# A change to a kernel

A Trainium2 kernel in raw Bass. Each change is traced through the code before it is run; then its result is given, and at the end why.

## The inputs

From the reference program:

~~~python
D_MODEL = 1024
BATCH = 1
SEQ = 256
DEPTH = 1
MEM_LEN = 256
MLA_NOPE = 128
MLA_ROPE = 64
MLA_V = 128
MLA_HEADS = D_MODEL // MLA_V
MLA_KV_RANK = 256
GLA_HEADS = 4
GLA_DK = D_MODEL // 2 // GLA_HEADS
GLA_DV = D_MODEL // GLA_HEADS
GLA_GATE_RANK = 16
GLA_GATE_NORMALIZER = 16.0
GLA_CHUNK = 64
MEM_HEADS = 4
MEM_DQK = 64
MEM_DV = D_MODEL // MEM_HEADS
N_BRANCHES = 3
D_FF = 4 * D_MODEL
ATTN_BLOCK = 128
ROPE_THETA = 10000.0
EPS = 1e-6
IN_SPLITS = (
    MLA_HEADS * (MLA_NOPE + MLA_ROPE),
    MLA_KV_RANK,
    MLA_ROPE,
    GLA_HEADS * GLA_DK,
    GLA_HEADS * GLA_DK,
    GLA_HEADS * GLA_DV,
    GLA_GATE_RANK,
    GLA_HEADS * GLA_DV,
    MEM_HEADS * MEM_DQK,
    N_BRANCHES * D_MODEL,
)
D_IN = sum(IN_SPLITS)
GRID_W = 64
CTX_LEN = 256
HEAD_DIM = 64
A_HEADS = 8
A_KV_HEADS = 2
A_GROUPS = A_HEADS // A_KV_HEADS
B_HEADS = 8
B_KV_HEADS = 2
B_GROUPS = B_HEADS // B_KV_HEADS
WINDOW = 128
BLOCK = 128
D_FF_2 = 2816
CONV_WIDTH = 3
LN_EPS = 1e-5
N_MOD = 6
def setup_inputs(seed=0):
    out = dict(first_inputs(seed))
    for name, value in second_inputs(seed + 1).items():
        if name != "x":
            out[name + "_2"] = value
    return out
def setup_inputs(seed=0):
    import zlib
    import numpy as np
    out = dict(_drawn_inputs(seed))
    spreads = {}
    factors = {'g_mix': 4.041,
     'b_gate': 8.0,
     'g_ckv': 8.0,
     'g_q_nope': 8.0,
     'g_k_nope': 8.0,
     'g_q_rope': 8.0,
     'g_k_rope': 8.0,
     'b_gla_gate': 8.0,
     'g_gla_out': 8.0,
     'g_mem': 8.0,
     'g_q_mem': 8.0,
     'g_k_mem': 8.0,
     'g_ffn': 3.334,
     'ctx_2': 8.0,
     'c_ctx_2': 6.141,
     'b_mod_2': 5.738,
     'b_in_2': 8.0,
     'attn_sink_2': 8.0,
     'q_norm_g_2': 8.0,
     'k_norm_g_2': 8.0,
     'w_branch_b_2': 2.958,
     'ln1_b_2': 2.876,
     'conv_b_2': 8.0,
     'ln2_b_2': 2.85}
    for name, (base, spread) in spreads.items():
        noise = np.random.default_rng([zlib.crc32(name.encode()), seed]).standard_normal(out[name].shape)
        drawn = base * np.exp(spread * noise) if base else spread * noise
        out[name] = jnp.asarray(drawn.astype(out[name].dtype))
    for name, factor in factors.items():
        out[name] = (out[name] * factor).astype(out[name].dtype)
    return out
~~~

## The kernel

This version passes the check below. Parts that the changes do not touch are left out, as marked.

~~~python
from contextlib import ExitStack
import numpy as np
import concourse.bass as bass
import concourse.mybir as mybir
F32 = mybir.dt.float32
F32R = mybir.dt.float32r
I32 = mybir.dt.int32
I8 = mybir.dt.int8
ALU = mybir.AluOpType
ACT = mybir.ActivationFunctionType
AX = mybir.AxisListType
P = 128
D = 1024
SEQ = 256
T = SEQ // P
KT = D // P
NEG = -1e30
EPS = 1e-6
H_MLA, NOPE, ROPE, V_MLA, KV_RANK = 8, 128, 64, 128, 256
H_GLA, DK_GLA, DV_GLA, GATE_RANK = 4, 128, 256, 16
# ... lines 21 to 24 left out
COL = {}
for _name, _w in WIDTHS.items():
    COL[_name] = sum(WIDTHS[n] for n in list(WIDTHS)[:list(WIDTHS).index(_name)])
HEADS, KVH, HD = 8, 2, 64
# ... lines 29 to 36 left out
COLS = 512
# ... lines 38 to 41 left out
    def done(self, ins):
        self.n += 1
        ins.then_inc(self.sem, 1)
        self.eng.wait_ge(self.sem, self.n if self.i is None else self.n + self.per * self.i)
# ... lines 46 to 67 left out
class Plan:
    def __init__(self):
        self.no, self.unit, self.landed, self.cols = {}, {}, [], []
        loads = [0] * RING
        for i, (name, kts, per_unit) in enumerate(panels()):
            self.no[name], self.unit[name] = i, len(self.landed)
            for u in range(len(self.landed), len(self.landed) + kts // UNIT):
                loads[u % RING] += 16 * per_unit
                self.landed.append(loads[u % RING])
                self.cols.append(NARROW.get(name, COLS))
        self.units = len(self.landed)
    def bank(self, name):
        return self.no[name] % 2, self.no[name] // 2
# ... lines 81 to 111 stand in the diff
             + [f"gla.{s}.{t}" for s in range(1, 8) for t in range(T)]
             + [f"MLA.{i}" for i in range(H_MLA)] + [f"AB.{i}" for i in range(2 * HEADS * T)])
LT_ORDER = ["me", "h", "y", "hc", "h2", "x2", "oab", "ym", "x3"]
def hybrid_kernel(nc, a, out):
    ctx = ExitStack()
    with ctx:
        def sem(name):
            return ctx.enter_context(nc.semaphore(name))
        def sb(name, shape, dt=F32, scope=ctx):
            return scope.enter_context(nc.sbuf_tensor(name, shape, dt))
        acc = [ctx.enter_context(nc.psum_tensor(f"acc{i}", [P, T, COLS], F32)) for i in range(2)]
        tb = [ctx.enter_context(nc.psum_tensor(f"turned{i}", [P, COLS], F32)) for i in range(2)]
# ... lines 124 to 128 left out
        lta = [sb(f"lta_{n}", [P, KT, SEQ], F32R) for n in ("hi", "lo")]
        ident = sb("ident", [P, P])
# ... lines 131 to 134 left out
        modc = sb("modc", [P, 48])
# ... lines 136 to 144 left out
        work = sb("work", [P, T, D])
        stat = sb("stat", [P, 8, 16])
# ... lines 147 to 156 left out
        GAIN, at = {}, 0
# ... lines 158 to 175 left out
        gqT, gkT = ar(4096, H_GLA, SEQ), ar(5120, H_GLA, SEQ)
# ... lines 177 to 205 left out
        ltb = [sb(f"ltb_{n}", [P, KT, SEQ], F32R) for n in ("hi", "lo")]
        kvx = sb("kvx", [P, T, COLS])
# ... lines 208 to 212 left out
        qkv = sb("qkv", [P, T, 1536], F32, three)
        qT = [sb(f"qT_{b}", [P, HEADS // 2, SEQ], F32, three) for b in "ab"]
        kT = [sb(f"kT_{b}", [P, KVH, 2 * SEQ], F32, three) for b in "ab"]
        kdup = sb("kdup", [P, 4, T, KVH * 2 * HD], F32, three)
        gate2 = sb("gate2", [P, T, 2 * D], F32, three)
        oab = sb("oab", [P, T, D], F32, three)
        ym = work
# ... lines 220 to 234 left out
        t_free = [sem(f"turned_free{i}") for i in range(2)]
# ... lines 236 to 243 left out
        gate_in, gate_sig = sem("gate_in"), sem("gate_sigmoid")
# ... lines 245 to 250 left out
        def ev(name):
            if name not in once:
                once[name] = sem(name)
            return once[name]
# ... lines 255 to 404 left out
        def _(pe):
            pe.sem_inc(unit_used, RING)
            def unit(name, k, lhs, n=COLS, first_kt=None, i=None, per=0):
                u, (s, cnt) = PLAN.unit[name] + k, PLAN.bank(name)
                du, dc = (per * i, per // 8 * i) if i is not None else (0, 0)
                kt0 = UNIT * k if first_kt is None else first_kt
                last = k == units_of(name) - 1
                if k == 0:
                    pe.wait_ge(panel_out[s], cnt + 1 + dc)
                pe.wait_ge(split_ready, RING + u + 1 + du)
                for t in range(T):
                    for kk in range(UNIT):
                        tok = slice(t * P, (t + 1) * P)
                        pairs = [(1, whi), (0, whi), (0, wlo)]
                        for j, (part, w) in enumerate(pairs):
                            ins = pe.matmul(acc[s][:, t, 0:n], lhs[part][:, kt0 + kk, tok], w[:, u % RING, kk, 0:n],
                                            start=(k == 0 and kk == 0 and j == 0),
                                            stop=(last and kk == UNIT - 1 and j == 2))
                ins.then_inc(unit_used, 1)
# ... lines 424 to 428 left out
            def t_begin(name):
                b, k = T_USE[name]
                pe.wait_ge(t_free[b], k + 1)
                return tb[b], t_full[b]
            def turn_tokens(name, src, kts=KT, ready=None):
                for g in range(kts // 2):
                    if ready and g % 2 == 0:
                        pe.wait_ge(ev(ready), g // 2 + 1)
                    bank, full = t_begin(f"{name}.{g}" if kts > 2 else name)
                    for kk in range(2):
                        for t in range(T):
                            c = P * (2 * g + kk)
                            ins = pe.transpose(bank[:, 256 * kk + P * t:256 * kk + P * t + P],
                                               src[:, t, c:c + P], ident[:])
                    ins.then_inc(full, 1)
# ... lines 444 to 474 left out
            def mod_panel(c):
                bank, full = t_begin(f"mod.{c}")
                if c == 0:
                    pe.wait_ge(ev("sic_ready"), 1)
                pe.wait_ge(mod_free, 4 * c + 4)
                for k in range(KT // UNIT):
                    pe.wait_ge(mod_landed[k], 16 * (c + 1))
                    for kk in range(UNIT):
                        kt = UNIT * k + kk
                        ins = pe.matmul(bank[0:2, :], sic[:, kt:kt + KT + 1:KT], wm[:, k, kk],
                                        start=(kt == 0), stop=(kt == KT - 1))
                    ins.then_inc(mod_free if kt < KT - 1 else full, 1)
            def mod_turn(c):
                b, k = T_USE[f"mod.{c}"]
                pe.wait_ge(t_free[b], k + 2)
                bank, full = t_begin(f"modt.{c}")
                for j in range(4):
                    ins = pe.transpose(bank[:, 2 * j:2 * j + 2], modrow[:, P * j:P * j + P], ident[0:2, 0:2])
                ins.then_inc(full, 1)
            def lt_wait(name, g=3):
                pe.wait_ge(lt_ready, lt_done(name, g))
# ... lines 496 to 533 left out
            for name in ("mqT", "mkT"):
                b, k = T_USE[name]
                pe.wait_ge(t_free[b], k + 2)
# ... lines 537 to 548 left out
            def fill(names, first, n):
                for j in range(first, first + n):
                    unit(names[j // 4], j % 4, lta)
# ... lines 552 to 556 left out
            for g in ("gqT.0", "gqT.1", "gkT.0", "gkT.1"):
                b, k = T_USE[g]
                pe.wait_ge(t_free[b], k + 2)
            qg = ["Q1", "Q2", "G20", "G21"]
            for s in range(9):
# ... lines 562 to 564 left out
                if s == 1:
                    bank, full = s_begin("gla.off")
# ... lines 567 to 569 left out
                    ins.then_inc(full, 1)
                else:
                    for t in range(T):
                        bank, full = s_begin(f"gla.{max(s - 1, 0)}.{t}")
# ... lines 574 to 577 left out
                        ins.then_inc(full, 1)
# ... lines 579 to 587 left out
            for t in range(T):
                for g in range(2):
                    bank, full = t_begin(f"go.{2 * t + g}")
# ... lines 591 to 597 left out
                    ins.then_inc(full, 1)
            pe.wait_ge(ev("ckT_ready"), 1)
            for c in range(4):
                unit(f"UKV{c}", 0, ckT)
# ... lines 602 to 609 stand in the diff
                for j in range(2):
                    for t in range(T):
                        c = 192 * (2 * g + j)
                        ins = pe.transpose(bank[:, 256 * j + P * t:256 * j + P * t + P], q[:, t, c:c + P], ident[:])
                ins.then_inc(full, 1)
                unit("G11", g, lta)
            for g in range(2):
                bank, full = t_begin(f"qr.{g}")
# ... lines 618 to 621 left out
                ins.then_inc(full, 1)
            bank, full = t_begin("kp")
            for t in range(T):
                ins = pe.transpose(bank[:, P * t:P * t + P], kpe[:, t, :], ident[:])
            ins.then_inc(full, 1)
            pe.wait_ge(ev("k_normed"), 1)
            for g in range(4):
                bank, full = t_begin(f"kn.{g}")
# ... lines 630 to 633 left out
                ins.then_inc(full, 1)
            for g in ("kn.2", "kn.3"):
                b, k = T_USE[g]
                pe.wait_ge(t_free[b], k + 2)
# ... lines 638 to 645 left out
            def mla_values(h, bank, pT):
                for t in range(T):
                    for kt in range(t + 1):
                        ins = pe.matmul(bank[:, P * t:P * t + P], pT[:, P * (t + kt):P * (t + kt) + P],
# ... lines 650 to 664 stand in the diff
            def up_turn(c, i=None):
                pe.wait_ge(up_done, c + 1 + (2 * i if i is not None else 0))
                for g in range(2):
                    b, k = T_USE[f"WU{c}.{g}"]
                    pe.wait_ge(t_free[b], k + 1 + (2 * i if i is not None else 0))
# ... lines 670 to 685 left out
            for c in range(2):
                for k in range(D_FF // P // UNIT):
                    if c == 0 and k == 2:
                        up_turn(7)
                    if c == 0 and k % 2 == 0:
                        for g in range(2):
# ... lines 692 to 698 stand in the diff
            turn_tokens("x2", x)
# ... lines 700 to 734 stand in the diff
                br, h, t = ab_step(i)
                lane = slice(64 * (h % 2), 64 * (h % 2) + 64)
                return pe.matmul(bank[:, :], qT[br][lane, h // 2, P * t:P * t + P], kT[br][lane, h // GROUP, :],
                                 start=True, stop=True)
            def ab_values(i, bank, pT):
                br, h, t = ab_step(i)
                for kt in range(4):
                    v = qkv[:, kt, 768 * br + 640:768 * br + 768] if kt < 2 else \
                        kvx[:, kt - 2, 256 * br + 128:256 * br + 256]
# ... lines 744 to 763 stand in the diff
            def gate_rows(name):
                for g in range(2):
                    bank, full = t_begin(f"{name}.{g}")
                    pe.wait_ge(ev("ones_ready"), 1)
                    pe.wait_ge(ev(f"{name}_diag"), g + 1)
# ... lines 769 to 774 stand in the diff
            def conv_turn(c, i=None):
                s, k = PLAN.bank(f"UP{c}")
                pe.wait_ge(panel_out[s], k + 2 + (i if i is not None else 0))
                for g in range(2):
                    b, k = T_USE[f"UP{c}.{g}"]
                    pe.wait_ge(t_free[b], k + 1 + (2 * i if i is not None else 0))
# ... lines 781 to 803 left out
        def _(act):
# ... lines 805 to 813 left out
            def ahead(pos):
                while cursor[0] < min(pos + AHEAD, PLAN.units):
                    split(cursor[0])
                    cursor[0] += 1
            def panel_wait(name, du=0):
                act.wait_ge(unit_used, RING + last_unit(name) + 1 + du)
            def evac(name, dst, n=COLS, func=ACT.Copy):
                ahead(last_unit(name) + 1)
# ... lines 822 to 829 stand in the diff
                        .then_inc(lt_hi, 1)
            def sqrt(name, view):
                act.wait_ge(ev(f"{name}_var"), 1)
                act.activation(view, view, ACT.Sqrt).then_inc(ev(f"{name}_std"), 1)
            def t_out(name, dst, n=COLS, scale=1.0, parts=None):
                b, k = T_USE[name]
                act.wait_ge(t_full[b], k + 1)
                act.activation(dst, tb[b][0:(parts or P), 0:n], ACT.Copy, scale=scale).then_inc(t_free[b], 1)
            def attend(name, n, exps, at_scores, at_turn, blocks, after=None):
                def exp(i):
                    ahead(at_scores(i))
                    g = STEPS[name][0] + i
                    b, _ = S_USE[f"{name}.{i}"]
                    act.wait_ge(soft_ready, g + 1)
                    exps(i, g % 2, sc[b]).then_inc(s_free[b], 1)
                exp(0)
                for i in range(n):
                    if i + 1 < n:
                        exp(i + 1)
                    ahead(at_turn(i))
                    if i >= 2:
                        b, k = T_USE[f"{name}.O{i - 2}"]
                        act.wait_ge(t_full[b], k + 1)
                    t_out(f"{name}.PT{i}", probT[:, (STEPS[name][0] + i) % 2, 0:P * blocks], P * blocks)
                    if after:
                        after(i)
# ... lines 856 to 858 left out
            for k, src in enumerate((a["conv_w_2"][0], a["conv_w_2"][1], a["conv_w_2"][2], a["conv_b_2"])):
                act.dma_start(vrow[1 + k // 2][44 * (k % 2):44 * (k % 2) + 44, :],
                              src.rearrange("(r c) -> r c", c=P)).then_inc(ev("rows_landed"), 16)
# ... lines 862 to 953 left out
            act.wait_ge(t_free[b], k + 2)
# ... lines 955 to 982 left out
            u0 = PLAN.unit["G00"]
# ... lines 984 to 1003 left out
            def up_relu(c, i=None):
                s, _ = PLAN.bank(f"WU{c}")
                panel_wait(f"WU{c}", 8 * i if i is not None else 0)
                act.activation(up[c % 2][:], acc[s][:], ACT.Relu).then_inc(panel_out[s], 1)
            evac("WU0", up[0][:], func=ACT.Relu)
            u0 = PLAN.unit["WU1"]
# ... lines 1010 to 1022 left out
            ahead(PLAN.unit["WD0"] + 2)
            up_hi_of(7)
# ... lines 1025 to 1036 stand in the diff
                    act.activation(soft[:, slot, 6:7], GAIN["attn_sink_2"][:, h:h + 1], ACT.Exp,
                                   bias=soft[:, slot, 2:3])
# ... lines 1039 to 1054 stand in the diff
                evac(f"OUT{c}", work[:, :, COLS * c:COLS * c + COLS])
            sqrt("ln1", stat[:, 1, 4:6])
            ahead(PLAN.unit["UP0"])
            lt_act("x3", ltb)
            def conv_of(c, i=None):
                d = i if i is not None else 0
                act.wait_ge(ev("tap_ready"), c + 1 + 2 * d)
                for j in range(4):
                    b, k = T_USE[f"UP{c}.{j // 2}"]
                    act.wait_ge(t_full[b], k + 1 + 2 * d)
                    act.activation(conv[:, j], tb[b][:, 256 * (j % 2):256 * (j % 2) + 256], ACT.Identity,
                                   bias=tap[:, 3, j:j + 1], scale=tap[:, 1, j:j + 1]).then_inc(conv_lin, 1)
                b, k = T_USE[f"UP{c}.0"]
                act.wait_ge(t_free[b], k + 2 + 2 * d)
# ... lines 1069 to 1074 left out
            def upv_out(c, i=None):
                s, _ = PLAN.bank(f"UP{c}")
                panel_wait(f"UP{c}", 8 * i if i is not None else 0)
                act.copy(upv[c % 2][:], acc[s][:]).then_inc(panel_out[s], 1)
            evac("UP0", upv[0][:])
            u0 = PLAN.unit["UP1"]
# ... lines 1081 to 1099 left out
        def _(dve):
            order = Order(dve, dve_order)
            done = order.done
            for s in panel_out + t_free + s_free:
                dve.sem_inc(s, 1)
            dve.sem_inc(split_ready, RING)
            dve.sem_inc(mod_free, KT // UNIT)
            dve.sem_inc(bias_used, 2)
# ... lines 1108 to 1114 left out
            def ahead(pos):
                while cursor[0] < min(pos + AHEAD, PLAN.units):
                    split(cursor[0])
                    cursor[0] += 1
            def panel_wait(name):
                ahead(last_unit(name) + 1)
                dve.wait_ge(unit_used, RING + last_unit(name) + 1)
                return acc[PLAN.bank(name)[0]]
# ... lines 1123 to 1125 left out
            def frees(name, ins):
                s, k = PLAN.bank(name)
                ins.then_inc(panel_out[s], 1)
                dve.wait_ge(panel_out[s], k + 2)
            def biased(name, dst):
                p, n = panel_wait(name), n_gate[name]
                twice = (n // 2 + 1) + (1 if n % 2 == 0 and n >= n_gate["CX"] else 0)
                dve.wait_ge(bias_landed[n % 2], 16 * twice)
# ... lines 1134 to 1146 stand in the diff
                    dve.wait_ge(t_full[b], k + 1)
                    if scale is None:
                        ins = dve.tensor_copy(turn[:, g % 2], tb[b][:])
                    else:
                        for kk in range(2):
                            half, c = slice(256 * kk, 256 * kk + 256), 2 * g + kk
                            if shift is None:
                                ins = dve.tensor_scalar(turn[:, g % 2, half], tb[b][:, half], scale[:, c:c + 1], None,
                                                        ALU.mult)
                            else:
# ... lines 1157 to 1165 stand in the diff
                done(dve.tensor_tensor(scratch, src, src, ALU.mult))
                done(dve.tensor_reduce(dst, scratch, AX.X, ALU.add))
            def var(view, n, eps=EPS):
                return dve.tensor_scalar(view, view, 1.0 / n, eps, ALU.mult, ALU.add)
            def inverse(name, view):
                dve.wait_ge(ev(f"{name}_std"), 1)
                done(dve.reciprocal(view, view))
# ... lines 1173 to 1179 left out
            def mod_row(c):
                b, k = T_USE[f"mod.{c}"]
                dve.wait_ge(t_full[b], k + 1)
                dve.tensor_copy(modrow[:], tb[b][0:2, :]).then_inc(t_free[b], 1)
                dve.sem_inc(mod_free, 1)
            def mod_out(c):
                b, k = T_USE[f"modt.{c}"]
                dve.wait_ge(t_full[b], k + 1)
                m = tb[b][:, 0:8].rearrange("p (j e) -> p j e", e=2)
                if c < 4:
                    done(dve.tensor_tensor(modx[:, 4 * c:4 * c + 4], m[:, :, 1], col("b_mod_2", 4 * c, 4), ALU.add))
                dve.tensor_tensor(modc[:, 4 * c:4 * c + 4], m[:, :, 0], col("b_mod_2", 4 * c, 4), ALU.add)\
                    .then_inc(t_free[b], 1)
                dve.wait_ge(t_free[b], k + 2)
            def attend(name, n, maxima, sums, weigh, at_scores, at_turn, after=None):
# ... lines 1195 to 1201 left out
                for i in range(n + 1):
# ... lines 1203 to 1209 left out
                    if i >= 1:
                        b, k = T_USE[f"{name}.O{i - 1}"]
                        dve.wait_ge(t_full[b], k + 1)
                        weigh(i - 1, soft[:, (STEPS[name][0] + i - 1) % 2, 8:10], tb[b]).then_inc(t_free[b], 1)
# ... lines 1214 to 1224 left out
            for g, dst in enumerate((vcol[:], ccol[:, 0:2], ccol[:, 2:4])):
# ... lines 1226 to 1229 left out
                dve.tensor_copy(dst, src).then_inc(t_free[b], 1)
                dve.wait_ge(t_free[b], k + 2)
            dve.sem_inc(ev("vec_ready"), 1)
# ... lines 1233 to 1447 left out
            var(stat[:, 5, :], ROPE).then_inc(ev("qq_var"), 1)
            dve.sem_inc(ev("kk_free"), 1)
# ... lines 1450 to 1453 left out
            x1, x2 = ck[:, :, 256:288], ck[:, :, 288:320]
# ... lines 1455 to 1463 left out
            for t in range(T):
# ... lines 1465 to 1467 left out
                rope(y[:, :, 0:32], y[:, :, 32:64], x12[:, :, 0:32], x12[:, :, 32:], *ang,
                     work[:, t, 768:1024].rearrange("p (h c) -> p h c", c=32))
                ahead(PLAN.unit["G10"] + 2 + t)
            dve.sem_inc(ev("q_normed"), 1)
# ... lines 1472 to 1485 stand in the diff
            inverse("og", stat[:, 6, 0:8])
            for t in range(T):
# ... lines 1488 to 1505 left out
            u0 = PLAN.unit["G00"]
# ... lines 1507 to 1509 left out
            for g in (0, 1):
                b, k = T_USE[f"MLA.O{H_MLA - 1 - g}"]
                dve.wait_ge(t_free[b], k + 2)
            for c in range(2):
                part = slice(COLS * c, COLS * c + COLS)
# ... lines 1515 to 1521 stand in the diff
                p = panel_wait(name)
# ... lines 1523 to 1535 stand in the diff
                   .then_inc(ev("h2_scaled"), 1)
            biased("CX", kvx[:])
            lt_dve("h2", ltb, col("g_ffn", 0, 8))
# ... lines 1539 to 1542 left out
            def up_lo(c, i=None):
                for g in range(2):
                    b, _ = T_USE[f"WU{c}.{g}"]
# ... lines 1546 to 1548 left out
                    dve.tensor_tensor(lo.rearrange("p a b -> p (a b)"), tb[b][:],
                                      hi.bitcast(F32).rearrange("p a b -> p (a b)"), ALU.subtract)\
                        .then_inc(t_free[b], 1)
            ahead(PLAN.unit["WU1"])
            up_square(0)
            u0 = PLAN.unit["WU1"]
# ... lines 1555 to 1568 left out
            up_lo(7)
            for c in range(2):
# ... lines 1571 to 1593 stand in the diff
                ang = [rot[:, f, t, 32:64].rearrange("p (f c) -> p f c", f=2).unsqueeze(1).broadcast_to([P, n, 2, 16])
                       for f in (1, 0)]
                rope(quarter(dst, 0), quarter(dst, 1), quarter(src, 0), quarter(src, 1), *ang,
                     room[:, 0:32 * n].rearrange("p (h f c) -> p h f c", f=2, c=16))
# ... lines 1598 to 1631 stand in the diff
                br, h, t = ab_step(i)
                if br == 0:
# ... lines 1634 to 1641 left out
            def ab_sums(i, s):
# ... lines 1643 to 1645 left out
            def ab_weigh(i, r, bank):
                br, h, t = ab_step(i)
# ... lines 1648 to 1673 stand in the diff
                        b, k = T_USE[f"{name}.0"]
                        dve.wait_ge(t_full[b], k + 1)
# ... lines 1676 to 1678 left out
                    dve.sem_inc(ev(f"{name}_diag"), 1)
                for g in range(2):
                    part = slice(COLS * g, COLS * g + COLS)
# ... lines 1682 to 1686 left out
                    dve.sem_inc(t_free[b], 1)
                    done(dve.scalar_tensor_tensor(x[:, :, part], x[:, :, part], ALPHA, work[:, :, part], ALU.mult,
                                                  ALU.add))
            def layer_norm(name, each):
# ... lines 1691 to 1697 left out
                var(stat[:, 1, 4:6], D, LN_EPS).then_inc(ev(f"{name}_var"), 1)
                inverse(name, stat[:, 1, 4:6])
                dve.wait_ge(ev(f"{name}_landed"), 32)
                for t in range(T):
                    done(dve.scalar_tensor_tensor(x[:, t, :], x[:, t, :], stat[:, 1, 4 + t:5 + t], lnrow[:, 0], ALU.mult,
                                                  ALU.mult))
                    done(dve.tensor_tensor(x[:, t, :], x[:, t, :], lnrow[:, 1], ALU.add))
                    dve.sem_inc(ev(each), 1)
            ahead(PLAN.unit["UP0"])
            gated_residual("gate1", "OUT", 16)
            layer_norm("ln1", "x3_ready")
            dve.sem_inc(ev("ln1_done"), 1)
            lt_dve("x3", ltb, modc[:, 32:40], modc[:, 24:32])
# ... lines 1711 to 1714 left out
            def conv_taps(c, i=None):
                d = i if i is not None else 0
                for j in range(4):
                    b, _ = T_USE[f"UP{c}.{j // 2}"]
# ... lines 1719 to 1725 left out
                    if j % 2 == 1:
                        dve.sem_inc(t_free[b], 1)
# ... lines 1728 to 1730 left out
                dve.sem_inc(ev("conv_prod"), 1)
# ... lines 1732 to 1738 left out
            u0 = PLAN.unit["UP1"]
# ... lines 1740 to 1764 left out
def build(nc, shapes):
    views = {}
    for name in _INS:
        shape, dt = shapes[name]
# ... lines 1769 to 1780 left out
~~~

## The check

Each version is built for the chip and then run in the instruction-level simulator with its race detector on. The run must end, and the outputs must be finite and agree with the reference within bounds. A version can fail by a data race, a semaphore race, a deadlock, NaN or inf, wrong values, a read of memory that it has not written, or a refusal by the build. The simulator fills memory that was never written with NaN and refuses most reads of bytes that still belong to an earlier tile. The race detector takes semaphore waits and drains, with what follows from them, as order. Queue order serves between TensorE's matmuls and transposes, except in the row-tile case below; on another engine it does not order a compute instruction's write after an earlier compute instruction's read, whatever the distance. It also counts as data races, when nothing orders them, two engines on one PSUM bank and 32-partition quadrant, reads included; two matmuls from different row tiles of one tiling mode into one bank and quadrant; and two Pool instructions in which different Q7 cores both read or both write the same 16 partitions, the cores being counted from each operand's start partition. A wait on an engine's compute instruction covers its earlier compute instructions. Most reads of SBUF or PSUM bytes last written under another tensor's name are refused, padding included.

## Change 1, to the kernel above

~~~diff
--- before.py
+++ after.py
@@ -81,31 +81,34 @@
 PLAN = Plan()
 def uses(names, banks=2):
     return {n: (i % banks, i // banks) for i, n in enumerate(names)}
+AB_KEYS, AB_QUERIES, AB_OUT = 12, 13, 18
+def ab_units(i):
+    return (i + 1) // 2 if i <= 16 else 8 + i - 16 if i <= 24 else 16 + (min(i, 32) - 24 + 1) // 2
+IN_DONE, BA_DONE = (7, 15, 19, 23), (26, 30)
 def t_names():
     g = lambda n, k: [f"{n}.{i}" for i in range(k)]
     mod = lambda first, n: [f"{v}.{c}" for c in range(first, first + n) for v in ("mod", "modt")]
     out = g("vec", 3) + g("me", 4) + g("h", 4) + ["aT", "z.0", "z.1", "mqT", "mkT", "ck"]
     out += attention_t("MEM", H_MEM)
-    out += g("gqT", 2) + g("gkT", 2) + mod(0, 4) + g("go", 4) + ["mod.4", "modt.4", "mod.5", "modt.5"]
+    out += g("gqT", 2) + g("gkT", 2) + mod(0, 4) + g("go", 4) + mod(4, 1)
     out += ["qn.0", "qn.1", "qn.2", "qn.3", "qr.0", "qr.1", "kp"] + g("kn", 4)
     out += attention_t("MLA", H_MLA)
-    out += ["mod.6"] + g("y", 4) + ["modt.6", "mod.7"] + g("hc", 4) + ["modt.7"] + g("h2", 4)
+    out += ["mod.5"] + g("y", 4) + ["modt.5", "mod.6"] + g("hc", 4) + ["modt.6"] + g("h2", 4)
     out += [f"WU{c}.{i}" for c in range(8) for i in range(2)]
-    out += ["mod.8"] + g("x2", 4) + ["modt.8", "mod.9"] + g("kA", 2) + ["modt.9", "mod.10"] + g("qA", 2)
-    out += ["modt.10", "mod.11"] + g("kB", 2) + ["modt.11"] + g("qB", 2)
-    out += attention_t("AB", 2 * HEADS * T)
-    out += g("oab", 4) + g("ym", 4) + g("gate1", 2) + g("x3", 4)
+    out += ["mod.7"] + g("x2", 4) + ["modt.7"] + mod(8, 2) + g("kA", 2) + g("qA", 2)
+    out += attention_t("AB", 2 * HEADS * T, {AB_KEYS: g("kB", 2), AB_QUERIES: g("qB", 2), AB_OUT: g("oab", 4)[:2]})
+    out += g("oab", 4)[2:] + g("ym", 4) + mod(10, 2) + g("gate1", 2) + g("x3", 4)
     out += [f"UP{c}.{i}" for c in range(11) for i in range(2)]
     out += g("gate2", 2)
     return out
-def attention_t(name, n, extra=()):
+def attention_t(name, n, extra={}):
     out = []
     for i in range(n + 1):
         if i < n:
             out.append(f"{name}.PT{i}")
         if i >= 1:
             out.append(f"{name}.O{i - 1}")
-        out += extra[i:i + 1]
+        out += extra.get(i, [])
     return out
 T_USE = uses(t_names())
 S_USE = uses([f"MEM.{i}" for i in range(H_MEM)] + ["gla.0.0", "gla.0.1", "gla.off"]
@@ -602,8 +605,6 @@
             panel("G10", lta)
             mod_panel(4)
             mod_turn(4)
-            mod_panel(5)
-            mod_turn(5)
             pe.wait_ge(ev("q_normed"), 1)
             for g in range(4):
                 bank, full = t_begin(f"qn.{g}")
@@ -650,15 +651,15 @@
                                         kv[:, kt, 256 * h + P:256 * h + 2 * P], start=(kt == 0), stop=(kt == t))
                 return ins
             attend("MLA", H_MLA, mla_scores, 3, mla_values, lambda i: fill(["G00", "G01"], i, 1))
-            mod_panel(6)
+            mod_panel(5)
             turn_tokens("y", r_gla, ready="branches_mixed")
             panel("WO0", lta, new="y")
-            mod_turn(6)
+            mod_turn(5)
             panel("WO1", lta)
-            mod_panel(7)
+            mod_panel(6)
             pe.wait_ge(ev("ctx_landed"), 16)
             turn_tokens("hc", ar(8192, T, D))
-            mod_turn(7)
+            mod_turn(6)
             panel("CX", lta, new="hc")
             pe.wait_ge(ev("h2_scaled"), T)
             turn_tokens("h2", work)
@@ -692,7 +693,7 @@
                             b, n = T_USE[f"WU{k // 2}.{g}"]
                             pe.wait_ge(t_free[b], n + 2)
                     unit(f"WD{c}", k, ff)
-            mod_panel(8)
+            mod_panel(7)
             for s in range(2):
                 p, k = PLAN.bank(f"WD{s}")
                 pe.wait_ge(panel_out[p], k + 2)
@@ -700,35 +701,38 @@
             for c in range(3):
                 panel(f"IN{c}", lta, new="x2" if c == 0 else None)
                 if c == 0:
-                    mod_turn(8)
-            mod_panel(9)
-            for br, (kn, qn) in enumerate((("kA", "qA"), ("kB", "qB"))):
-                pe.wait_ge(ev(f"{kn}_normed"), 1)
+                    mod_turn(7)
+            for c in (8, 9):
+                mod_panel(c)
+                mod_turn(c)
+            def turn_keys(br):
+                name = ("kA", "kB")[br]
+                pe.wait_ge(ev(f"{name}_normed"), 1)
                 for g in range(KVH):
-                    bank, full = t_begin(f"{kn}.{g}")
+                    bank, full = t_begin(f"{name}.{g}")
                     for j in range(2):
                         for t in range(T):
                             ins = pe.transpose(bank[:, 256 * j + P * t:256 * j + P * t + P],
                                                kdup[:, 2 * br + j, t, P * g:P * g + P], ident[:])
                     ins.then_inc(full, 1)
-                mod_turn(9 + 2 * br)
-                if br == 0:
-                    mod_panel(10)
-                pe.wait_ge(ev(f"{qn}_normed"), 1)
+            def turn_queries(br):
+                name = ("qA", "qB")[br]
+                pe.wait_ge(ev(f"{name}_normed"), 1)
                 for g in range(2):
-                    bank, full = t_begin(f"{qn}.{g}")
+                    bank, full = t_begin(f"{name}.{g}")
                     for j in range(2):
                         for t in range(T):
                             c = 768 * br + P * (2 * g + j)
                             ins = pe.transpose(bank[:, 256 * j + P * t:256 * j + P * t + P],
                                                qkv[:, t, c:c + P], ident[:])
                     ins.then_inc(full, 1)
-                if br == 0:
-                    mod_turn(10)
-                    mod_panel(11)
-            for g in ("kA.0", "kA.1", "qA.0", "qA.1", "kB.0", "kB.1", "qB.0", "qB.1"):
-                b, k = T_USE[g]
-                pe.wait_ge(t_free[b], k + 2)
+            def turned(*names):
+                for g in names:
+                    b, k = T_USE[g]
+                    pe.wait_ge(t_free[b], k + 2)
+            turn_keys(0)
+            turn_queries(0)
+            turned("kA.0", "kA.1", "qA.0", "qA.1")
             def ab_step(i):
                 return i // (HEADS * T), i % (HEADS * T) // T, i % T
             def ab_scores(i, bank):
@@ -744,20 +748,40 @@
                     ins = pe.matmul(bank[:, 0:HD], pT[:, P * kt:P * kt + P], v[:, HD * (h // GROUP):][:, 0:HD],
                                     start=(kt == 0), stop=(kt == 3))
                 return ins
-            in2 = ["IN3", "IN4", "IN5", "IN6"]
-            attend("AB", 2 * HEADS * T, ab_scores, 4, ab_values,
-                   lambda i: fill(in2, i // 2, 1) if i % 2 == 0 else None)
-            b, k = T_USE[f"AB.O{2 * HEADS * T - 1}"]
-            pe.wait_ge(t_free[b], k + 2)
-            b, k = T_USE[f"AB.O{2 * HEADS * T - 2}"]
-            pe.wait_ge(t_free[b], k + 2)
-            turn_tokens("oab", oab)
-            lt_wait("oab", 1)
-            for name in ("BA0", "BA1", "BB0", "BB1"):
-                if name == "BB0":
-                    lt_wait("oab")
+            filled = ["IN3", "IN4", "IN5", "IN6"]
+            def ab_fill(i):
+                for j in range(ab_units(i), ab_units(i + 1)):
+                    if j < 16:
+                        unit(filled[j // 4], j % 4, lta)
+                        continue
+                    if j == 16:
+                        lt_wait("oab", 1)
+                    unit(f"BA{(j - 16) // 2}", j % 2, ltb, first_kt=2 * (j % 2))
+            def turn_out(first, last):
+                for g in range(first, last):
+                    bank, full = t_begin(f"oab.{g}")
+                    for kk in range(2):
+                        for t in range(T):
+                            c = P * (2 * g + kk)
+                            ins = pe.transpose(bank[:, 256 * kk + P * t:256 * kk + P * t + P], oab[:, t, c:c + P], ident[:])
+                    ins.then_inc(full, 1)
+            def ab_between(i):
+                if i == AB_KEYS:
+                    turn_keys(1)
+                elif i == AB_QUERIES:
+                    turn_queries(1)
+                elif i == AB_QUERIES + 1:
+                    turned("kB.0", "kB.1", "qB.0", "qB.1")
+                elif i == AB_OUT:
+                    turned("AB.O14", "AB.O15")
+                    turn_out(0, 2)
+            attend("AB", 2 * HEADS * T, ab_scores, 4, ab_values, ab_fill, after=ab_between)
+            turned(f"AB.O{2 * HEADS * T - 1}", f"AB.O{2 * HEADS * T - 2}")
+            turn_out(2, 4)
+            lt_wait("oab")
+            for name in ("BB0", "BB1"):
                 for k in range(2):
-                    unit(name, k, ltb, first_kt=2 * k + (4 if name[1] == "B" else 0))
+                    unit(name, k, ltb, first_kt=4 + 2 * k)
             turn_tokens("ym", ym, ready="ym_ready")
             panel("OUT0", lta, new="ym")
             panel("OUT1", lta)
@@ -769,6 +793,9 @@
                     for j in range(4):
                         ins = pe.matmul(bank[:, P * j:P * j + P], ones[:], diag[:, j, :], start=True, stop=True)
                     ins.then_inc(full, 1)
+            for c in (10, 11):
+                mod_panel(c)
+                mod_turn(c)
             gate_rows("gate1")
             pe.wait_ge(ev("x3_ready"), T)
             turn_tokens("x3", x)
@@ -822,8 +849,8 @@
                 panel_wait(name)
                 s, _ = PLAN.bank(name)
                 act.activation(dst, acc[s][:, :, 0:n], func).then_inc(panel_out[s], 1)
-            def lt_act(name, lt):
-                for g in range(4):
+            def lt_act(name, lt, groups=range(4)):
+                for g in groups:
                     b, k = T_USE[f"{name}.{g}"]
                     act.wait_ge(t_free[b], k + 2)
                     act.copy(lt[0][:, 2 * g:2 * g + 2, :].rearrange("p a b -> p (a b)"), turn[:, g % 2])\
@@ -1025,12 +1052,14 @@
             ahead(PLAN.unit["IN0"])
             lt_act("x2", lta)
             ahead(PLAN.unit["IN3"])
-            sqrt("ab", stat[:, 2:4, :])
-            for br, names in enumerate((("kA", "qA"), ("kB", "qB"))):
+            def keys_out(br):
+                for g in range(KVH):
+                    t_out(f"{('kA', 'kB')[br]}.{g}", kT[br][:, g, :])
+            def queries_out(br):
                 for g in range(2):
-                    t_out(f"{names[0]}.{g}", kT[br][:, g, :])
-                for g in range(2):
-                    t_out(f"{names[1]}.{g}", qT[br][:, 2 * g:2 * g + 2, :].rearrange("p a b -> p (a b)"))
+                    t_out(f"{('qA', 'qB')[br]}.{g}", qT[br][:, 2 * g:2 * g + 2, :].rearrange("p a b -> p (a b)"))
+            keys_out(0)
+            queries_out(0)
             def ab_exps(i, slot, bank):
                 br, h = i // (HEADS * T), i % (HEADS * T) // T
                 if br == 0:
@@ -1039,16 +1068,26 @@
                 return act.activation(prob[:, slot, :], bank[:], ACT.Exp, bias=soft[:, slot, 2:3],
                                       scale=HD ** -0.5, accum_out=soft[:, slot, 4:5])
             def ab_after(i):
-                if i % 8 == 7:
-                    name = f"IN{3 + i // 8}"
+                if i == 4:
+                    sqrt("ab", stat[:, 2:4, :])
+                elif i == AB_KEYS:
+                    keys_out(1)
+                elif i == AB_QUERIES:
+                    queries_out(1)
+                elif i == AB_OUT:
+                    lt_act("oab", ltb, (0, 1))
+                if i in IN_DONE:
+                    n = IN_DONE.index(i)
+                    name = f"IN{3 + n}"
                     s, k = PLAN.bank(name)
-                    c = COLS * (i // 8)
+                    c = COLS * n
                     ahead(last_unit(name) + 1)
                     act.wait_ge(panel_out[s], k + 2)
                     act.activation(gate2[:, :, c:c + COLS], gate2[:, :, c:c + COLS], ACT.Sigmoid).then_inc(gate_sig, 1)
             u0 = PLAN.unit["IN3"]
-            attend("AB", 2 * HEADS * T, ab_exps, lambda i: u0 + max(i, 0) // 2, lambda i: u0 + i // 2 + 1, 4, ab_after)
-            lt_act("oab", ltb)
+            attend("AB", 2 * HEADS * T, ab_exps, lambda i: u0 + ab_units(max(i - 1, 0)), lambda i: u0 + ab_units(i + 1), 4,
+                   ab_after)
+            lt_act("oab", ltb, (2, 3))
             ahead(PLAN.unit["OUT0"])
             lt_act("ym", lta)
             for c in range(2):
@@ -1134,13 +1173,13 @@
                 frees(name, dve.tensor_tensor(dst, p[:], bias[:, n % 2].unsqueeze(1).broadcast_to([P, T, COLS]),
                                               ALU.add))
                 dve.sem_inc(bias_used, 1)
-            def lt_dve(name, lt, scale=None, shift=None):
+            def lt_dve(name, lt, scale=None, shift=None, groups=range(4)):
                 def low(g):
                     dve.wait_ge(lt_hi, lt_done(name, g))
                     dve.tensor_tensor(lt[1][:, 2 * g:2 * g + 2, :].rearrange("p a b -> p (a b)"), turn[:, g % 2],
                                       lt[0][:, 2 * g:2 * g + 2, :].bitcast(F32).rearrange("p a b -> p (a b)"),
                                       ALU.subtract).then_inc(lt_ready, 1)
-                for g in range(4):
+                for g in groups:
                     b, k = T_USE[f"{name}.{g}"]
                     if lt_done(name, g) > 2:
                         dve.wait_ge(lt_ready, lt_done(name, g) - 2)
@@ -1157,9 +1196,9 @@
                                 ins = dve.tensor_scalar(turn[:, g % 2, half], tb[b][:, half], scale[:, c:c + 1],
                                                         shift[:, c:c + 1], ALU.mult, ALU.add)
                     ins.then_inc(t_free[b], 1)
-                    if g >= 1:
+                    if g > groups[0]:
                         low(g - 1)
-                low(3)
+                low(groups[-1])
             def spread(v, n):
                 return v.unsqueeze(2).broadcast_to([P, v.shape[1], n])
             def squares(src, scratch, dst):
@@ -1472,14 +1511,13 @@
             dve.wait_ge(ev("kk_sq"), 1)
             done(dve.tensor_reduce(stat[:, 2, :], room, AX.X, ALU.add))
             var(stat[:, 2, :], NOPE).then_inc(ev("kk_var"), 1)
+            mod_row(4)
             ahead(PLAN.unit["G11"])
             inverse("kk", stat[:, 2, :])
             done(dve.tensor_tensor(kh, kh, spread(stat[:, 2, :], NOPE), ALU.mult))
             dve.sem_inc(ev("k_normed"), 1)
             gate_in_psum("G10")
-            for c in (4, 5):
-                mod_row(c)
-                mod_out(c)
+            mod_out(4)
             dve.wait_ge(ev("og_sum"), T * H_GLA)
             var(stat[:, 6, 0:8], DV_GLA).then_inc(ev("og_var"), 1)
             ahead(PLAN.unit["G11"] + 1)
@@ -1515,7 +1553,7 @@
                 gate_on(f"G0{c}", o_mla)
                 done(dve.tensor_tensor(r_gla[:, :, part], r_gla[:, :, part], o_mla[:, :, part], ALU.add))
                 dve.sem_inc(ev("branches_mixed"), 1)
-            mod_row(6)
+            mod_row(5)
             lt_dve("y", lta)
             for c in range(2):
                 name, part = f"WO{c}", slice(COLS * c, COLS * c + COLS)
@@ -1523,13 +1561,13 @@
                 frees(name, dve.tensor_tensor(x[:, :, part], x[:, :, part], p[:], ALU.add))
                 dve.sem_inc(ev("x1_ready"), 1)
                 if c == 0:
-                    mod_out(6)
-            mod_row(7)
+                    mod_out(5)
+            mod_row(6)
             dve.wait_ge(ev("h2_sum"), T)
             dve.tensor_scalar(stat[:, 1, 2:4], stat[:, 1, 0:2], 1.0 / D, EPS, ALU.mult, ALU.add)\
                 .then_inc(ev("h2_var"), 1)
             lt_dve("hc", lta, modx[:, 8:16], modx[:, 0:8])
-            mod_out(7)
+            mod_out(6)
             inverse("h2", stat[:, 1, 2:4])
             for t in range(T):
                 dve.tensor_scalar(work[:, t], x[:, t], stat[:, 1, 2 + t:3 + t], None, ALU.mult)\
@@ -1571,23 +1609,14 @@
                 name, part = f"WD{c}", slice(COLS * c, COLS * c + COLS)
                 p = panel_wait(name)
                 frees(name, dve.tensor_tensor(x[:, :, part], x[:, :, part], p[:], ALU.add))
-            mod_row(8)
+            mod_row(7)
             lt_dve("x2", lta, modc[:, 8:16], modc[:, 0:8])
             for c in range(3):
                 biased(f"IN{c}", qkv[:, :, COLS * c:COLS * c + COLS])
                 if c == 0:
-                    mod_out(8)
+                    mod_out(7)
             def heads(v, n):
                 return v.rearrange("p (h c) -> p h c", h=n)
-            done(dve.memset(stat[:, 3, :], 1.0))
-            normed = []
-            for t in range(T):
-                normed.append((heads(qkv[:, t, 768:1280], HEADS), stat[:, 2, 8 * t:8 * t + 8], "q_norm_g_2"))
-                normed.append((heads(qkv[:, t, 1280:1408], KVH), stat[:, 3, 2 * t:2 * t + 2], "k_norm_g_2"))
-                normed.append((heads(kvx[:, t, 256:384], KVH), stat[:, 3, 4 + 2 * t:6 + 2 * t], "k_norm_g_2"))
-            for v, s, _ in normed:
-                squares(v, heads(work[:, 0, 0:64 * v.shape[1]], v.shape[1]), s)
-            var(stat[:, 2:4, :], HD).then_inc(ev("ab_var"), 1)
             def rope_2d(dst, src, n, t, room):
                 def quarter(v, e):
                     return v.rearrange("p h (f e c) -> p h f e c", f=2, e=2)[:, :, :, e, :]
@@ -1598,34 +1627,37 @@
             def twice(dst, src):
                 d = dst.rearrange("p (h e c) -> p h e c", e=2, c=HD)
                 done(dve.tensor_copy(d, src.unsqueeze(2).broadcast_to([P, KVH, 2, HD])))
-            def branch(br):
-                q0, k0, x0 = 768 * br, 768 * br + 512, 256 * br
-                kn, qn = (("kA", "qA"), ("kB", "qB"))[br]
+            def keys(br):
+                k0, x0 = 768 * br + 512, 256 * br
                 for t in range(T):
                     rope_2d(heads(work[:, t, 512:640], KVH), heads(qkv[:, t, k0:k0 + 128], KVH), KVH, t, work[:, t, 640:1024])
                     twice(kdup[:, 2 * br, t, :], heads(work[:, t, 512:640], KVH))
                     twice(kdup[:, 2 * br + 1, t, :], heads(kvx[:, t, x0:x0 + 128], KVH))
-                dve.sem_inc(ev(f"{kn}_normed"), 1)
-                if br == 0:
-                    mod_row(9)
-                for t in range(T):
-                    src = heads(qkv[:, t, q0:q0 + 512], HEADS)
-                    rope_2d(heads(work[:, t, 0:512], HEADS), src, HEADS, t, work[:, t, 640:1024])
-                    done(dve.tensor_copy(src, heads(work[:, t, 0:512], HEADS)))
-                    if br == 0 and t == 0:
-                        mod_out(9)
-                        done(dve.tensor_scalar(modc[:, 32:40], modc[:, 32:40], 1.0, None, ALU.add))
-                        mod_row(10)
-                dve.sem_inc(ev(f"{qn}_normed"), 1)
-            branch(0)
-            inverse("ab", stat[:, 2:4, :])
-            for v, s, gain in normed:
-                done(dve.tensor_tensor(v, v, spread(s, HD), ALU.mult))
-                done(dve.tensor_tensor(v, v, GAIN[gain].unsqueeze(1).broadcast_to([P, v.shape[1], HD]), ALU.mult))
-            mod_out(10)
-            mod_row(11)
-            branch(1)
-            mod_out(11)
+                dve.sem_inc(ev(("kA_normed", "kB_normed")[br]), 1)
+            def queries(br, t):
+                src = heads(qkv[:, t, 768 * br:768 * br + 512], HEADS)
+                rope_2d(heads(work[:, t, 0:512], HEADS), src, HEADS, t, work[:, t, 640:1024])
+                done(dve.tensor_copy(src, heads(work[:, t, 0:512], HEADS)))
+            def normed(t):
+                return ((heads(qkv[:, t, 768:1280], HEADS), stat[:, 2, 8 * t:8 * t + 8], "q_norm_g_2"),
+                        (heads(qkv[:, t, 1280:1408], KVH), stat[:, 3, 2 * t:2 * t + 2], "k_norm_g_2"),
+                        (heads(kvx[:, t, 256:384], KVH), stat[:, 3, 4 + 2 * t:6 + 2 * t], "k_norm_g_2"))
+            def norm_sums(t):
+                for v, s, _ in normed(t):
+                    squares(v, heads(work[:, 0, 0:64 * v.shape[1]], v.shape[1]), s)
+            def norm(t):
+                for v, s, gain in normed(t):
+                    done(dve.tensor_tensor(v, v, spread(s, HD), ALU.mult))
+                    done(dve.tensor_tensor(v, v, GAIN[gain].unsqueeze(1).broadcast_to([P, v.shape[1], HD]), ALU.mult))
+            keys(0)
+            for t in range(T):
+                queries(0, t)
+            dve.sem_inc(ev("qA_normed"), 1)
+            for c in (8, 9):
+                mod_row(c)
+                mod_out(c)
+            done(dve.tensor_scalar(modc[:, 32:40], modc[:, 32:40], 1.0, None, ALU.add))
+            done(dve.memset(stat[:, 3, :], 1.0))
             def ab_step(i):
                 return i // (HEADS * T), i % (HEADS * T) // T, i % T
             def ab_maxima(i, s, bank):
@@ -1648,26 +1680,49 @@
                 c = 512 * br + HD * h
                 return dve.tensor_scalar(oab[:, t, c:c + HD], bank[:, 0:HD], r[:, 0:1], None, ALU.mult)
             def ab_after(i):
-                if i % 8 == 7:
-                    c = i // 8
+                if i in (1, 2):
+                    norm_sums(i - 1)
+                elif i == 3:
+                    var(stat[:, 2:4, :], HD).then_inc(ev("ab_var"), 1)
+                elif i == 5:
+                    inverse("ab", stat[:, 2:4, :])
+                    norm(0)
+                elif i == 6:
+                    norm(1)
+                elif i == 8:
+                    keys(1)
+                elif i in (10, 11):
+                    queries(1, i - 10)
+                    if i == 11:
+                        dve.sem_inc(ev("qB_normed"), 1)
+                elif i == AB_OUT:
+                    lt_dve("oab", ltb, groups=(0, 1))
+                if i in IN_DONE:
+                    c = IN_DONE.index(i)
                     biased(f"IN{3 + c}", gate2[:, :, COLS * c:COLS * c + COLS])
+                if i in BA_DONE:
+                    merge(0, BA_DONE.index(i))
+            def merge(br, c):
+                name, part = f"B{'AB'[br]}{c}", slice(COLS * c, COLS * c + COLS)
+                p = panel_wait(name)
+                dve.wait_ge(gate_sig, 6 + 2 * br + 2)
+                g = gate2[:, :, D * br + COLS * c:D * br + COLS * c + COLS]
+                if br == 0:
+                    frees(name, dve.tensor_tensor(ym[:, :, part], p[:], g, ALU.mult))
+                else:
+                    frees(name, dve.tensor_tensor(g, p[:], g, ALU.mult))
+                    done(dve.tensor_tensor(ym[:, :, part], ym[:, :, part], g, ALU.add))
+                    dve.sem_inc(ev("ym_ready"), 1)
             u0 = PLAN.unit["IN3"]
-            attend("AB", 2 * HEADS * T, ab_maxima, ab_sums, ab_weigh, lambda i: u0 + i // 2,
-                   lambda i: u0 + min(i // 2 + 1, 16), ab_after)
-            lt_dve("oab", ltb)
-            dve.wait_ge(gate_sig, 6 + 4)
-            for br in range(2):
-                for c in range(2):
-                    name, part = f"B{'AB'[br]}{c}", slice(COLS * c, COLS * c + COLS)
-                    p = panel_wait(name)
-                    g = gate2[:, :, D * br + COLS * c:D * br + COLS * c + COLS]
-                    if br == 0:
-                        frees(name, dve.tensor_tensor(ym[:, :, part], p[:], g, ALU.mult))
-                    else:
-                        frees(name, dve.tensor_tensor(g, p[:], g, ALU.mult))
-                        done(dve.tensor_tensor(ym[:, :, part], ym[:, :, part], g, ALU.add))
-                        dve.sem_inc(ev("ym_ready"), 1)
+            attend("AB", 2 * HEADS * T, ab_maxima, ab_sums, ab_weigh, lambda i: u0 + ab_units(max(i - 1, 0)),
+                   lambda i: u0 + ab_units(i + 1), ab_after)
+            lt_dve("oab", ltb, groups=(2, 3))
+            for c in range(2):
+                merge(1, c)
             lt_dve("ym", lta)
+            for c in (10, 11):
+                mod_row(c)
+                mod_out(c)
             def gated_residual(name, src, first):
                 for g in range(2):
                     if g == 1:
~~~

### Trace

1. The hunks in order.
   - `t_names`/`attention_t`: reorders uses of the two `tb` banks. "mod.5" to "mod.8", "mod.10" and "mod.11" move later, and kB, qB and oab.0/1 go inside AB at steps 12, 13 and 18. `ab_units`, `IN_DONE` and `BA_DONE` are new.
   - PE: the calls for mod panels 6, 7 and 8 are renumbered in place to 5, 6 and 7, and panels 8 and 9 run in a loop after the IN panels. `turn_keys`, `turn_queries`, `turned`, `turn_out`, `ab_fill` and `ab_between` are new. BA0/BA1 move inside AB, and mod 10/11 go before `gate_rows("gate1")`.
   - ACT: `lt_act` gets groups; `keys_out`/`queries_out` are new; sqrt of `stat[:, 2:4]`, the B turns and the first half of oab move into `ab_after`.
   - DVE: `lt_dve` gets groups; `mod_row(4)` moves before `inverse("kk")`; branch B norm and rope go into AB steps 1 to 11; `merge` is split; mod 10/11 follow `lt_dve("ym")`.

2. Do the turned-bank lists agree with program order? PE after G10: mod.4, modt.4, qn; list: `mod(4, 1)`, then qn. After MLA: mod.5, y, modt.5, mod.6, hc, modt.6, h2, as listed. Then mod.7, x2, modt.7, mod.8, modt.8, mod.9, modt.9, kA, qA, AB. After AB: oab.2/3, ym, mod.10/11, gate1, x3. Each matches. The count removed before WU and the count before UP keep their parity.

3. Does `mod_row(4)` earlier on DVE close a cycle? It waits for mod.4, behind panel G10. DVE's last printed `ahead` before it is `G10 + 2 + t`, with t=1 giving G10+3; with any positive AHEAD all four units are split. ACT is released by `kk_var`, incremented before `mod_row(4)`. mod.4 also needs go.2 freed; those evacuation lines are left out. `mod_out(4)` stays after `gate_in_psum("G10")`, so qn.1 still waits for a `mod_out` behind that gate. No cycle is visible.

4. mod counters: `mod_free` starts at 4. A panel adds 3 from PE and 1 from `mod_row`, so panel c waits for exactly 4c+4. Panel 9 waits 40 = 4+9*4, panel 11 waits 48. `modrow` is rewritten only after mod.(c+1) is full, and PE matmuls complete in order (the Trainium skill, "TensorE: Matmul & The Clock Gate"), so modt.c has read it. The DMA feeder of `wm` is left out; if it shared a queue ahead of the IN3 loads, mod.11 would stall it. Printed lines do not decide this.

5. modc values: x2 reads columns 0:16 (chunks 0 to 3). gate1 reads from 16 (chunks 4 and 5), with 5 written by `mod_out(5)` during WO. x3 reads 24:40 (chunks 6 to 9), and the +1 on 32:40 follows `mod_out(9)`. Chunks 10 and 11 fill 40:48 before gate2.

6. `ab_units`: 0→0, 1→1, 2→1, 15→8, 16→8, 17→9, 20→12, 24→16, 25→17, 27→18, 29→19, 31→20, 33→20. Fills: IN3 at i=0,2,4,6; IN4 at 8..14; IN5 at 16..19; IN6 at 20..23; BA0 at 24,26; BA1 at 28,30. `IN_DONE` = 7,15,19,23 and `BA_DONE` = 26,30 come no earlier than the last units. Twenty units = 16+4, all issued once.

7. Accumulator banks: IN5 (i=16) needs IN3 freed at 7; IN6 (20) needs IN4 at 15; BA0 (24) needs IN5 at 19; BA1 (28) needs IN6 at 23; BB0 needs BA0 at 26. All are behind PE.

8. Split rings: `at_scores(i+1)` = ab_units(i), the units issued through fill(i-1). `at_turn(i)` = ab_units(i+1), through fill(i). For i≤15 they equal the old formulas: at_turn(7)=4, old 7//2+1=4. `panel_wait` in merge asks for unit 18 at i=26 (at_turn 18) and 20 at i=30 (20). Nothing demands a split beyond what the PE has reached.

9. Branch B data. Sums at 1 and 2, `ab_var` at 3, ACT sqrt at 4, DVE inverse at 5, norm at 5 and 6, keys at 8, queries at 10 and 11, PE turns at 12 and 13, `turned` at 14, first B scores for step 16. Is anything overwritten under a PE read? Norm writes qkv 768:1408 and kvx 256:384; A values read qkv 640:768 and kvx 128:256; B values read 1408:1536 and 384:512. Disjoint. `stat[:, 3]` is memset before the sums, so Sqrt reads no stale value. Each write is followed by `done`, or by the awaited `ab_std`.

10. oab at 18. oab.0 and oab.1 cover columns 0:512, written by steps 0..15. `turned("AB.O14","AB.O15")` waits for `ab_weigh`'s increments, and B steps write 512 upward. oab.0 needs PT18 freed (ACT), oab.1 needs O17 freed by DVE's `weigh(17)` in iteration 18.

11. Does the handshake at 18 deadlock? DVE `low(0)` waits `lt_hi`, raised by ACT's `lt_act` in after(18). ACT first runs `exp(19)`, which needs `soft_ready` from maxima(19). If DVE took maxima(19) only in iteration 19, it would hang. DVE's loop body is left out, but seven lines stand between `def attend` and `for i in range(n + 1)`, room for a leading helper like ACT's `exp` plus a first call. A one-step lead would have maxima(19) done by then. The hang is not shown, though a residual doubt remains.

12. lt counts: oab groups 0,1 then 2,3 keep `lt_done` consecutive; group 2 waits for group 0's ready. `low(g-1)` runs for g>groups[0], then `low(groups[-1])`: each group once. BA reads kt 0..3 of `ltb` after `lt_wait("oab", 1)`, while later writes touch kt 4..7. BB reads 4..7 after the full wait.

13. merge: br 0 needs sigmoids of IN3 and IN4, `gate_sig` ≥ 8, raised by after(7) and after(15); br 1 needs 10. The thresholds fit. `ym` is `work`, whose rope scratch ended at i=11 with `done`; ACT writes `work` from OUT only after the ym panels.

14. PE `attend` is called with `after=`; its signature is left out. `attention_t` already carried `extra`, so such a hook is plausible.

15. Weighing: no printed line yields a fault. The riskiest access is the oab turn inside step 18, closed by `turned("AB.O14", "AB.O15")`, `lt_wait("oab", 1)` and an apparent one-step lead of maxima. Remaining risk is a deadlock through the hidden DVE loop or the hidden `wm` feeder. The forecast is a pass.

Verdict before the run: it passes the check (chance of passing: 74 in 100).

### Result

The version deadlocked.

~~~text
DeadlockException: Deadlock detected!
simulate(): machine quiescent with 31 timeline(s) still parked — deadlock:
  core 0 I-4622: parked on SemWait { wait: SyncWait { sync_type: semaphore, id: 105, ant_name: Some("split_ready"), wait_mode: sem_ge_imm, wait_value: Some(204), wait_reg: None }, receive_overhead_ns: 29 }
  core 0 I-477: parked on SemWait { wait: SyncWait { sync_type: semaphore, id: 105, ant_name: Some("split_ready"), wait_mode: sem_ge_imm, wait_value: Some(204), wait_reg: None }, receive_overhead_ns: 0 }
  core 0 I-6493: parked on SemWait { wait: SyncWait { sync_type: semaphore, id: 106, ant_name: Some("unit_used"), wait_mode: sem_ge_imm, wait_value: Some(204), wait_reg: None }, receive_overhead_ns: 8 }
  core 0 I-8725: parked on SemWait { wait: SyncWait { sync_type: semaphore, id: 10
~~~

## Trying a fix

The message parks two timelines on `split_ready` 204 and one on `unit_used` 204; the fourth line is cut. A unit waits for `RING + u + 1`, so 204 is one unit whose split never comes; I-4622 is likely PE, I-6493 ACT. PE runs `OUT0` and `OUT1`, eight units, before `mod_panel(10)`. DVE's last `ahead` before them is in `merge(1, 1)`, likely position `OUT0`, so it splits only AHEAD units further. The added DVE loop over (10, 11) then makes `mod_row(10)` wait for mod.10, which stands behind `OUT1`; DVE's `ahead(PLAN.unit["UP0"])` comes later still. With AHEAD below eight, likely here, the wait is circular. DVE must split the OUT units before `mod_row(10)`. Moving that `ahead` keeps the late modulation; the other moved `mod_row` calls showed no such gap.

~~~diff
--- before.py
+++ after.py
@@ -1721,4 +1721,5 @@
                 merge(1, c)
             lt_dve("ym", lta)
+            ahead(PLAN.unit["UP0"])
             for c in (10, 11):
                 mod_row(c)
@@ -1759,5 +1760,4 @@
                     done(dve.tensor_tensor(x[:, t, :], x[:, t, :], lnrow[:, 1], ALU.add))
                     dve.sem_inc(ev(each), 1)
-            ahead(PLAN.unit["UP0"])
             gated_residual("gate1", "OUT", 16)
             layer_norm("ln1", "x3_ready")
~~~

The moved `ahead` lets PE finish `OUT0` and `OUT1` and reach mod.10 while DVE is not yet waiting for it. ACT makes the same splits in its two `evac` calls, and both accumulator banks are freed by the BB merges. No count or space changes. The remaining risk is the left-out feeder of `wm`, or a race that the deadlock hid; a pass is the likelier outcome. Chance of passing: 82 in 100.

The patched version passed the check.

The run confirms that the deadlock ends when DVE's `ahead` stands before `mod_row(10)`, and no second fault shows; the patched version was not run on a chip. It does not establish the values of AHEAD and RING, or which engines the message's instruction numbers belong to: those readings rest on left-out lines, as the "likely" in the try says. The patch cures the fault by moving one call. It gives up no part of the change. The try's words "while DVE is not yet waiting for it" claim too much: DVE may already wait in `mod_row(10)` when PE reaches mod.10, and the wait ends because the units before it have been split.

## Why change 1 failed

The rule comes from the code: a semaphore wait never ends if its increment lies behind a wait that can end only after it. An engine that splits units for PE must therefore have split all that PE consumes before the result it waits for. Before the change, `mod_row(11)` stood ahead of the AB attention, and no printed wait for a modulation panel separated `lt_dve("ym", lta)` from `ahead(PLAN.unit["UP0"])`. A chip would hang too (not run), since its engines follow the same waits.

The trace in hindsight. Step 8 stopped too early. Its conclusion, "Nothing demands a split beyond what the PE has reached", tests only whether an engine asks for too much, and only for the AB attention and the merges inside it. The opposite question, whether DVE blocks before splitting what PE still needs, was not put after AB. Step 3 had asked it for mod.4, citing the last printed `ahead` of `G10 + 2 + t`; the same test at mod.10 finds the gap.

Step 2 checked only the order of bank uses there, and step 4 only `mod_free`, `modrow` and a possible feeder stall. Step 15 is the false step: it says that "no printed line yields a fault", although the gap between the last `ahead` and `mod_row(10)` is printed, and it placed the deadlock risk in the attention loop and the `wm` feeder. The patched version passes with both untouched. The `ab_units` counts of step 6 and the mod.4 result of step 3 hold.

To carry over. When a wait on another engine's result, or the work that stands before that result, is moved or added, and the waiting engine also prepares the other's operands, count the units that must be consumed before that result and compare them with how far the waiting engine's last look-ahead call before the wait reaches.
